# A change to a kernel

A Trainium2 kernel in raw Bass for eight cores. Each change is traced through the code before it is run; then its result is given, and at the end why.

## The inputs

From the reference program:

~~~python
D_MODEL = 1024
BATCH = 1
SEQ = 1024
DEPTH = 1
DEC_BATCH = 8
DEC_SEQ = 1
PAST_LEN = 8192
PAGE_SIZE = 128
CHUNK = 128
GM_HEADS = 8
GM_DIM = D_MODEL // 2 // GM_HEADS
GM_WIDTH = GM_HEADS * GM_DIM
N_HEADS = 8
KV_HEADS = 2
HEAD_DIM = 64
GROUP = N_HEADS // KV_HEADS
WINDOW = 128
ATT_BLOCK = 128
ROPE_THETA = 10000.0
Q_WIDTH = N_HEADS * HEAD_DIM
KV_WIDTH = KV_HEADS * HEAD_DIM
D_FF = 3 * D_MODEL
CONV_W = 3
EPS = 1e-6
IN_WIDTH = 2 * GM_WIDTH + Q_WIDTH + 2 * KV_WIDTH + 2 * D_MODEL
kernel_name = 'hybrid_gmlp_swa_sink_convffn_step'
_drawn_inputs = setup_inputs
def setup_inputs(seed: int = 0) -> dict:
    key = jax.random.key(seed)
    ks = jax.random.split(key, 24)
    f32 = jnp.float32
    w_buf = min(WINDOW, PAST_LEN)
    nrm = lambda k, shape, s: jax.random.normal(k, shape, f32) * s
    return {
        'x_prompt': nrm(ks[0], (BATCH, SEQ, D_MODEL), 1.0),
        'x_sample': nrm(ks[1], (DEC_BATCH, DEC_SEQ, D_MODEL), 1.0),
        'cache_swa_k': nrm(ks[2], (DEPTH, DEC_BATCH, w_buf, KV_HEADS, HEAD_DIM), 1.0),
        'cache_swa_v': nrm(ks[3], (DEPTH, DEC_BATCH, w_buf, KV_HEADS, HEAD_DIM), 1.0),
        'state_ffn_conv': nrm(ks[4], (DEPTH, DEC_BATCH, CONV_W - 1, 2 * D_FF), 1.0),
        'g_mix': 1.0 + nrm(ks[5], (DEPTH, D_MODEL), 0.05),
        'w_in': nrm(ks[6], (DEPTH, D_MODEL, IN_WIDTH), D_MODEL ** -0.5),
        'ln_v_g': 1.0 + nrm(ks[7], (DEPTH, GM_WIDTH), 0.05),
        'ln_v_b': nrm(ks[8], (DEPTH, GM_WIDTH), 0.02),
        'w_s': nrm(ks[9], (DEPTH, GM_HEADS, CHUNK, CHUNK), CHUNK ** -0.5),
        'b_s': 1.0 + nrm(ks[10], (DEPTH, GM_HEADS, CHUNK), 0.1),
        'sinks': nrm(ks[11], (DEPTH, N_HEADS), 0.5),
        'w_pa': nrm(ks[12], (DEPTH, GM_WIDTH, D_MODEL), GM_WIDTH ** -0.5),
        'w_pb': nrm(ks[13], (DEPTH, Q_WIDTH, D_MODEL), Q_WIDTH ** -0.5),
        'w_o': nrm(ks[14], (DEPTH, D_MODEL, D_MODEL), D_MODEL ** -0.5),
        'g_ffn': 1.0 + nrm(ks[15], (DEPTH, D_MODEL), 0.05),
        'w_up': nrm(ks[16], (DEPTH, D_MODEL, 2 * D_FF), D_MODEL ** -0.5),
        'conv_w': nrm(ks[17], (DEPTH, CONV_W, 2 * D_FF), CONV_W ** -0.5),
        'conv_b': nrm(ks[18], (DEPTH, 2 * D_FF), 0.02),
        'w_down': nrm(ks[19], (DEPTH, D_FF, D_MODEL), D_FF ** -0.5),
        'g_final': 1.0 + nrm(ks[20], (D_MODEL,), 0.05),
    }
def setup_inputs(seed=0):
    import zlib
    import numpy as np
    out = dict(_drawn_inputs(seed))
    spreads = {}
    factors = {'ln_v_b': 2.959, 'sinks': 8.0, 'conv_b': 3.944}
    for name, (base, spread) in spreads.items():
        noise = np.random.default_rng([zlib.crc32(name.encode()), seed]).standard_normal(out[name].shape)
        drawn = base * np.exp(spread * noise) if base else spread * noise
        out[name] = __import__('jax').numpy.asarray(drawn.astype(out[name].dtype))
    for name, factor in factors.items():
        out[name] = (out[name] * factor).astype(out[name].dtype)
    return out
~~~

## The kernel

This version passes the check below. Parts that the changes do not touch are left out, as marked.

~~~python
import numpy as np
import concourse.bass as bass
from concourse import mybir
F32 = mybir.dt.float32
F16 = mybir.dt.float16
ALU = mybir.AluOpType
ACT = mybir.ActivationFunctionType
AX = mybir.AxisListType
CORES = 8
P = 128
D = 1024
SEQ = 1024
HALO = 2
EX = HALO + 1
T = P + EX
S = T - 1
TP = P + HALO
TK = T + P
KT = D // P
GMW = 512
HEADS, KVH, HD = 8, 2, 64
GRP = HEADS // KVH
SCALE = HD ** -0.5
DFF = 3 * D
NPAIR = DFF // P
EPS = 1e-6
MASKED = -1.0e30
ER = EX * HEADS
CH = 2 * KT * P
NW = 7
NH = 6
W_UP, X_UP = 256.0, 16.0
# ... lines 33 to 47 stand in the diff
EARLY, MOST = 10, 2
LATE = 22
def build(nc, x_own, x_prev, w_all, cols, rope, eye, lnv, ws_t, ws_ex, bs_t, mask, mask_ex, sink_rows, sink_ex,
          k_cache, v_cache, conv_par, conv_state,
          y, k_prompt, v_prompt, gm_prompt, gm_sample, k_sample, v_sample, v_new, conv_new):
    def sb(name, shape, dt=F32):
        return nc.alloc_sbuf_tensor(name, shape, dt)
    def sem(name):
        return nc.alloc_semaphore(name)
    W = sb("W", [P, NW, CH])
    Wh, Wl = sb("Wh", [P, NH, CH], F16), sb("Wl", [P, NH, CH], F16)
    X = sb("X", [P, KT, T])
    H = sb("H", [P, KT, T])
    Hh, Hl = sb("Hh", [P, KT, T], F16), sb("Hl", [P, KT, T], F16)
    ssum = sb("ssum", [P, TK])
# ... lines 63 to 69 stand in the diff
    band, bandE = sb("band", [P, 2 * P]), sb("bandE", [ER, T + P])
    Qz, Pe = sb("Qz", [P, EX, HEADS]), sb("Pe", [ER, T + P])
    PTe, PTx = sb("PTe", [P, 2, ER]), sb("PTx", [EX, ER])
    Kc, Vc = sb("Kc", [P, P + 1]), sb("Vc", [P, P])
    snk, snE = sb("snk", [P, 2, HEADS]), sb("snE", [ER, 2])
    mx, nm, sm, es, ri = (sb(n, [P, KVH, GRP]) for n in ("mx", "nm", "sm", "es", "ri"))
    stE = sb("stE", [ER, 6])
    bst, mv, lnr = sb("bst", [P, 2, 6]), sb("mv", [P, 2, 2]), sb("lnr", [P, 3, 2])
    vn, vnE = sb("vn", [P, GMW]), sb("vnE", [EX, GMW])
    wsE = sb("wsE", [EX, HEADS, EX])
    YB = sb("YB", [P, GRP, T])
# ... lines 81 to 85 left out
    size = lambda *n: (4 * int(np.prod(n)) + 31) // 32 * 32
    at = lambda name, shape, offset, dt=F32: nc.alloc_sbuf_tensor_at(name, shape, dt, offset=offset)
    R_X = base
    Xp, MG = at("Xp", [P, KT, P], R_X), at("MG", [P, KT, T], R_X)
    R_H0 = R_X + size(KT, T)
    H0, sig, sq = at("H0", [P, KT, TK], R_H0), at("sig", [P, 2 * KT, T], R_H0), at("sq", [P, KT, T], R_H0)
    R_Q = R_H0 + size(2 * KT, T)
    Q, Qsw = at("Q", [P, GRP, T], R_Q), at("Qsw", [P, GRP, T], R_Q + size(GRP, T))
    H1 = at("H1", [P, KT, T], R_Q)
# ... lines 95 to 100 stand in the diff
    PT = at("PT", [P, KVH, 2, GRP * P], R_A + size(16, P))
    R_B = R_A + size(32, P)
    lnvb = at("lnvb", [P, 2, GMW], R_B)
    ws = at("ws", [P, HEADS, P], R_B + size(2, GMW))
    R_C = R_B + size(2, GMW) + size(HEADS, P)
    gvT, bs, U, YA = (at(n, [P, 4, T], R_C + i * size(4, T)) for i, n in enumerate(("gvT", "bs", "U", "YA")))
    MGh, MGl = (at(n, [P, KT, T], R_A + i * size(KT, T), F16) for i, n in enumerate(("MGh", "MGl")))
# ... lines 108 to 113 left out
    PS = nc.alloc_psum_tensor("PS", [P, 8, 512], F32)
    PH = PS[:, :, :].rearrange("p b (h c) -> p b h c", h=2)
    def half(b, h, c0=0, c1=T):
        return PS[:, b, 256 * h + c0:256 * h + c1]
    def blk(b):
        return slice(b * P, (b + 1) * P)
    rows_of = (slice(0, HD), slice(HD, P))
    w_in = [sem(f"w_in{i}") for i in range(NW)]
    x_in = [sem("x_in0"), sem("x_in1"), sem("x_in2")]
    cols_in, eye_in, rope_in, band_in, sink_in, cache_in = (
        sem("cols_in"), sem("eye_in"), sem("rope_in"), sem("band_in"), sem("sink_in"), sem("cache_in"))
    lnv_in, ws_in, bs_in, conv_in = sem("lnv_in"), sem("ws_in"), sem("bs_in"), sem("conv_in")
    stored = sem("stored")
    w0_in = sem("w0_in")
    hi_done, lo_done, w_used = sem("hi_done"), sem("lo_done"), sem("w_used")
# ... lines 129 to 134 stand in the diff
    qz_rdy, kc_rdy, s_done, masked, nm_done, esin_done, exp_done, es_done, pn_done, pt_done, pt_rdy, pv_done, yb_rdy = (
        sem("qz_rdy"), sem("kc_rdy"), sem("s_done"), sem("masked"), sem("nm_done"), sem("esin_done"), sem("exp_done"),
        sem("es_done"), sem("pn_done"), sem("pt_done"), sem("pt_rdy"), sem("pv_done"), sem("yb_rdy"))
    se_done, maskedE, nmE_done, expE_done, pnE_done, ptE_done, ptE_rdy, pvE_done, ybE_rdy = (
        sem("se_done"), sem("maskedE"), sem("nmE_done"), sem("expE_done"), sem("pnE_done"), sem("ptE_done"),
        sem("ptE_rdy"), sem("pvE_done"), sem("ybE_rdy"))
    gv_rdy, gvt_done, lnv_done, lns_done, vn_rdy, tri_done, mix_done, ya_mix, u_rdy, ya_rdy, y_hi, ys_rdy = (
        sem("gv_rdy"), sem("gvt_done"), sem("lnv_done"), sem("lns_done"), sem("vn_rdy"), sem("tri_done"),
        sem("mix_done"), sem("ya_mix"), sem("u_rdy"), sem("ya_rdy"),
        sem("y_hi"), sem("ys_rdy"))
    th_done, mb_done, ma_done, mg_rdy, mg_hi, ms_rdy, x1_rdy, h1_rdy = (
        sem("th_done"), sem("mb_done"), sem("ma_done"), sem("mg_rdy"), sem("mg_hi"), sem("ms_rdy"),
        sem("x1_rdy"), sem("h1_rdy"))
    z_dve, z_act, cs_done, c0_done, tap1_done, conv_done, gelu_done, gt_done, g_hi, g_rdy, cnew_done, cq_rdy = (
        sem("z_dve"), sem("z_act"), sem("cs_done"), sem("c0_done"), sem("tap1_done"), sem("conv_done"),
        sem("gelu_done"), sem("gt_done"), sem("g_hi"), sem("g_rdy"), sem("cnew_done"), sem("cq_rdy"))
# ... lines 151 to 160 left out
    assert all(c in part for c in range(C_PB, C_O))
# ... lines 162 to 166 left out
    def back(c):
        return BACK if c in part else 1.0
# ... lines 169 to 175 left out
    def _(sp):
        def load_w(c):
            if c >= NW:
                old = c - NW
                sp.wait_ge(*((lo_done, part[old] + 1) if old in part else (w_used, old + 1)))
            sp.dma_start(W[:, c % NW, :], w_all[c]).then_inc(w_in[c % NW], 16)
        def load_x(i):
            sp.dma_start(X[:, 4 * i:4 * i + 4, :], x_own[:, 4 * i:4 * i + 4, :]).then_inc(x_in[i], 16)
        load_x(0)
# ... lines 185 to 212 stand in the diff
        sp.wait_ge(v_ev, 1)
        sp.dma_start(v_prompt, Vt[:, 0:P]).then_inc(stored, 16)
        sp.wait_ge(kc_rdy, 1)
        sp.dma_start(k_sample, Kc[:, 1:P + 1]).then_inc(stored, 16)
        sp.wait_ge(cache_in, 32)
        sp.dma_start(v_sample, Vc[:, :]).then_inc(stored, 16)
        sp.wait_ge(v_rdy, 1)
        sp.dma_start(v_new, VE[EX - 1:EX, :]).then_inc(stored, 16)
        sp.wait_ge(vn_rdy, 2)
        sp.dma_start(gm_prompt, vn[:, :]).then_inc(stored, 16)
        sp.dma_start(gm_sample, vnE[EX - 1:EX, :]).then_inc(stored, 16)
        for c in range(20, CHUNKS):
            load_w(c)
        sp.wait_ge(cnew_done, NPAIR + 1)
        sp.dma_start(conv_new, cnew[:, :, :, :]).then_inc(stored, 16)
# ... lines 228 to 232 left out
    def _(act):
        A = nc.scalar.activation
        n_hi = [0]
        def split_hi(n=1, used=CHUNKS):
            for _ in range(min(n, room(used) - n_hi[0])):
                s = n_hi[0]
                c = SPLIT[s]
                act.wait_ge(w_in[c % NW], 16 * (c // NW + 1))
                if s >= NH:
                    act.wait_ge(w_used, SPLIT[s - NH] + 1)
                A(Wh[:, s % NH, :], W[:, c % NW, :], ACT.Copy, scale=W_UP).then_inc(hi_done, 1)
                n_hi[0] += 1
        def split_hi_until(c, used):
            split_hi(max(0, min(MOST, split_until(c) - n_hi[0])), used)
        def norm_root(n, c):
            act.wait_ge(v_done, n)
            A(root[:, c], var[:, c], ACT.Sqrt).then_inc(root_done, 1)
        def split_h(n):
            act.wait_ge(h_rdy, n)
            A(Hh[:, :, :], H[:, :, :], ACT.Copy, scale=X_UP).then_inc(h_hi, 1)
        act.dma_start(colsb[:, :, :], cols).then_inc(cols_in, 16)
        for i in range(2):
            act.wait_ge(x_in[i], 16)
            A(sq1[:, 4 * i:4 * i + 4, 0:T], X[:, 4 * i:4 * i + 4, :], ACT.Square).then_inc(sq_done, 1)
# ... lines 257 to 263 stand in the diff
            return last
# ... lines 265 to 295 stand in the diff
                .then_inc(th_done, 1)
        def probs(g):
            act.wait_ge(pt_done, g + 1)
            A(PT[:, g, :, :], PS[:, 1 + 2 * g:3 + 2 * g, :], ACT.Copy).then_inc(pt_rdy, 1)
        def attended(g):
# ... lines 301 to 321 stand in the diff
            split_hi(MERGE_SPLITS[i])
            act.wait_ge(mg_rdy, i + 1)
            A(MGh[:, 2 * i:2 * i + 2, :], MG[:, 2 * i:2 * i + 2, :], ACT.Copy, scale=X_UP * MERGED).then_inc(mg_hi, 1)
        for i in range(4):
            split_hi(O_HI_SPLITS[i])
            act.wait_ge(x1_rdy, i + 1)
            A(sq[:, 2 * i:2 * i + 2, 0:T], X[:, 2 * i:2 * i + 2, :], ACT.Square).then_inc(sq_done, 1)
# ... lines 329 to 332 left out
        def conv0(j):
            if j >= NCC:
                act.wait_ge(gt_done, j - NCC + 1)
            if j >= UNNORMED:
                act.wait_ge(w_used, C_UP + j + 1)
                A(z[:, j % NCC, :, :], PH[:, up_bank(j), :, 0:T], ACT.Copy, scale=back(C_UP + j)).then_inc(z_act, 1)
            act.wait_ge(*z_of(j))
            for s in range(2):
                last = A(cc[:, j % NCC, s, :], z[:, j % NCC, s, :], ACT.Identity, scale=cpar[:, j, s, 2:3],
                         bias=cpar[:, j, s, 3:4])
# ... lines 343 to 378 left out
    def _(dve):
        V = nc.vector
        TT, STT, TS = V.tensor_tensor, V.scalar_tensor_tensor, V.tensor_scalar
        link = Link(dve, dve_step)
        n_lo = [0]
        def split_lo(n=1, used=CHUNKS):
            for _ in range(min(n, room(used) - n_lo[0])):
                s = n_lo[0]
                dve.wait_ge(hi_done, s + 1)
                STT(Wl[:, s % NH, :], W[:, SPLIT[s] % NW, :], W_UP, Wh[:, s % NH, :], ALU.mult, ALU.subtract)\
                    .then_inc(lo_done, 1)
                n_lo[0] += 1
        def split_lo_until(c, used):
            split_lo(max(0, min(MOST, split_until(c) - n_lo[0])), used)
        def newton(v, s, t, out, steps_sem, steps):
            link(V.reciprocal(t, v))
            dve.wait_ge(steps_sem, steps)
            link(TT(t, t, s, ALU.mult))
            link(STT(s, s, -0.5, t, ALU.mult, ALU.mult))
            return STT(out, s, 1.5, t, ALU.add, ALU.mult)
        def norm_mean(n, c, bank):
            dve.wait_ge(stat_done, n)
            TS(var[:, c], PS[:, bank, c], 1.0 / D, EPS, ALU.mult, ALU.add).then_inc(v_done, 1)
        def norm_rstd(n, c):
            dve.wait_ge(v_done, n)
            newton(var[:, c], root[:, c], tmp[:, c], rstd[:, c], root_done, n).then_inc(rstd_rdy, 1)
            dve.wait_ge(rstd_rdy, n)
        def rstd_over(n):
            return rstd[:, 0:T].unsqueeze(1).broadcast_to([P, n, T])
        def split_h(n):
            dve.wait_ge(h_hi, n)
            STT(Hl[:, :, :], H[:, :, :], X_UP, Hh[:, :, :], ALU.mult, ALU.subtract).then_inc(hs_rdy, 1)
        def merged_lo(i):
            t = slice(2 * i, 2 * i + 2)
            dve.wait_ge(mg_hi, i + 1)
            STT(MGl[:, t, :], MG[:, t, :], X_UP * MERGED, MGh[:, t, :], ALU.mult, ALU.subtract).then_inc(ms_rdy, 1)
        V.memset(ones[:, :], 1.0).then_inc(ones_set, 1)
        link(V.memset(mv[:, :, :], 1.0))
# ... lines 417 to 474 stand in the diff
                                              accum_out=mx[:, g, r:r + 1])
            last.then_inc(masked, 1)
            dve.wait_ge(masked, g + 1)
# ... lines 478 to 483 stand in the diff
        link(V.tensor_reduce(stE[:, 0:1], Pe[:, :], AX.X, ALU.max))
        link(STT(stE[:, 1:2], stE[:, 0:1], -SCALE, snE[:, 0:1], ALU.mult, ALU.min))
        TT(stE[:, 2:3], stE[:, 1:2], snE[:, 1:2], ALU.add).then_inc(nmE_done, 1)
        for g in range(KVH):
            dve.wait_ge(exp_done, g + 1)
            dve.wait_ge(es_done, g + 1)
            link(TT(ri[:, g, :], sm[:, g, :], es[:, g, :], ALU.add))
            link(V.reciprocal(ri[:, g, :], ri[:, g, :]))
# ... lines 492 to 515 stand in the diff
        V.tensor_copy(PTx[:, :], PS[0:EX, 5, 2 * ER:3 * ER]).then_inc(ptE_rdy, 1)
        split_lo(GATE_LO_SPLITS[3])
        dve.wait_ge(pvE_done, 1)
        for g in range(KVH):
            last = V.tensor_copy(YB[rows_of[g], :, P:T],
                                 PS[rows_of[g], 2, 0:ER].rearrange("p (e h) -> p h e", h=HEADS)
# ... lines 522 to 539 stand in the diff
        TT(cq[:, :, :], cq[:, :, :], cnew[:, :, :, 0], ALU.add).then_inc(cq_rdy, 1)
        V.tensor_copy(cnew[:, :, :, 5], cst[:, :, :, 1]).then_inc(cnew_done, 1)
# ... lines 542 to 550 stand in the diff
            if i % 2 == 0:
                dve.wait_ge(w_used, C_PB + i // 2 + 1)
                dve.wait_ge(th_done, 2 + i)
            STT(MG[:, 2 * i:2 * i + 2, :], sig[:, 2 * i:2 * i + 2, :], 1.0, PH[:, i, :, 0:T], ALU.add, ALU.mult)\
                .then_inc(mb_done, 1)
        for i in range(2):
            split_lo(PA_SPLITS[i])
            dve.wait_ge(w_used, C_PA + i + 1)
# ... lines 559 to 633 left out
    def _(pe):
        MM = nc.tensor.matmul
        TR = nc.tensor.transpose
        def wait_w(c):
            pe.wait_ge(*((lo_done, part[c] + 1) if c in part else (w_in[c % NW], 16 * (c // NW + 1))))
        def whole(c, i, out, x, first, last):
            return MM(out, W[:, c % NW, blk(i)], x, start=first, stop=last)
        def parts(c, i, out, x_hi, x_lo, first, last):
            s = part[c] % NH
            MM(out, Wh[:, s, blk(i)], x_hi, start=first, stop=False)
            MM(out, Wh[:, s, blk(i)], x_lo, start=False, stop=False)
            return MM(out, Wl[:, s, blk(i)], x_hi, start=False, stop=last)
        def pair(c, bank, x, x_hi=None, x_lo=None, ready=None):
            wait_w(c)
            for h in range(2):
                for k in range(KT):
                    if ready and h == 0:
                        pe.wait_ge(*ready(k))
                    ends = k == 0, k == KT - 1
                    if c in part:
                        last = parts(c, h * KT + k, half(bank, h), x_hi[:, k, :], x_lo[:, k, :], *ends)
                    else:
                        last = whole(c, h * KT + k, half(bank, h), x(k), *ends)
# ... lines 657 to 717 stand in the diff
            pair(c, 6 + i % 2, own, Hh, Hl)
        def probs(g):
            pe.wait_ge(pn_done, g + 1)
            for kt in range(2):
                for r in range(GRP):
# ... lines 723 to 759 stand in the diff
                if i % 2 == 0:
                    wait_w(c)
                for h in range(2):
                    for k in range(4):
                        n = 8 * (i % 2) + 4 * h + k
                        ends = k == 0, k == 3
                        if c in part:
                            last = parts(c, n, half(b0 + i, h), x_hi[:, k, :], x_lo[:, k, :], *ends)
                        else:
# ... lines 769 to 778 stand in the diff
            if i == 1:
                pe.wait_ge(ms_rdy, 4)
            pair(C_O + i, i, lambda k: MG[:, k, :], MGh, MGl, (lambda k: (mg_rdy, k // 2 + 1)) if i == 0 else None)
        for j in range(NPAIR):
            if j >= 7:
                pe.wait_ge(*z_of(j - 7))
            if j < UNNORMED:
                pair(C_UP + j, up_bank(j), lambda k: H1[:, k, :], ready=(lambda k: (h1_rdy, k + 1)) if j == 0 else None)
            else:
                if j == UNNORMED:
                    pe.wait_ge(h_rdy, 2)
                if C_UP + j in part:
# ... lines 791 to 797 stand in the diff
                n = m * NPAIR + k
                c = C_DN + n // 16
                if m == 0:
                    pe.wait_ge(g_rdy, k + 1)
                ends = k == 0, k == NPAIR - 1
# ... lines 803 to 807 left out
        for m in range(0, KT, 2):
# ... lines 809 to 811 left out
            down(m, range(0, 16)).then_inc(w_used, 1)
            wait_w(c + 1)
            down(m + 1, range(0, 8))
            if m == 0:
                down(m, range(16, LATE))
                wait_w(c + 2)
                down(m + 1, range(8, LATE))
                down(m, range(LATE, NPAIR)).then_inc(w_used, 1)
                down(m + 1, range(LATE, NPAIR)).then_inc(w_used, 1)
            else:
# ... lines 822 to 828 stand in the diff
    block_cm.__exit__(None, None, None)
def tiles_of(w):
    K, N = w.shape
    return w.reshape(K // P, P, N // P, P).transpose(2, 1, 0, 3)
def chunks_of(tiles):
# ... lines 834 to 836 left out
def kernel(**inputs):
# ... lines 838 to 841 left out
    w_in = a["w_in"][0]
    o_q = 2 * GMW
    o_k = o_q + HEADS * HD
    o_v = o_k + KVH * HD
    o_ga = o_v + KVH * HD
    o_gb = o_ga + D
    head_order = [h for r in range(GRP) for h in (r, GRP + r)]
    rows_b = np.concatenate([np.arange(h * HD, (h + 1) * HD) for h in head_order])
# ... lines 850 to 856 stand in the diff
    cols = np.stack([a["g_mix"][0], a["g_ffn"][0], a["g_final"]]).reshape(3, KT, P).transpose(2, 0, 1)
    half = HD // 2
    inv = (10000.0 ** (-np.arange(half) / half)).astype(f)
    i = np.arange(P)
    w_s, b_s, sinks = a["w_s"][0], a["b_s"][0], a["sinks"][0]
    ws_ex = np.zeros((EX, HEADS, EX), f)
# ... lines 863 to 866 left out
    bs = np.concatenate([b_s, b_s[:, 0:HALO], b_s[:, 0:1]], axis=1)
# ... lines 868 to 887 left out
    for c in range(CORES):
        halo = xp[P * (c + 1):P * (c + 1) + HALO] if c < CORES - 1 else np.zeros((HALO, D), f)
        before = xp[P * (c - 1):P * c] if c else np.zeros((P, D), f)
        pos = np.concatenate([np.arange(P * c, P * c + TP), [8192], np.arange(P * (c - 1), P * c)]).astype(f)
        ang = (pos[:, None] * inv[None, :]).astype(f)
        cos = np.tile(np.cos(ang).astype(f).T, (4, 1))
        sin = np.sin(ang).astype(f).T
# ... lines 895 to 897 left out
        own = {
# ... lines 899 to 921 left out
    last = o[-1]
# ... lines 923 to 930 left out
~~~

## The check

Each version is built for the chip and then run in the instruction-level simulator with its race detector on. The run must end, and the outputs must be finite and agree with the reference within bounds. A version can fail by a data race, a semaphore race, a deadlock, NaN or inf, wrong values, a read of memory that it has not written, or a refusal by the build. The simulator fills memory that was never written with NaN and refuses most reads of bytes that still belong to an earlier tile.

## Change 1, to the kernel above

~~~diff
--- before.py
+++ after.py
@@ -33,15 +33,17 @@
 BACK = 1 / (W_UP * X_UP)
 MERGED = BACK / 2
 WARM_UP = 10
-C_Q, C_KV, C_GV, C_U, C_GB, C_GA = 0, 2, 3, 5, 7, 11
+C_Q, C_GV, C_KV, C_U, C_GB, C_GA = 0, 2, 4, 5, 7, 11
 C_PB, C_PA, C_O, C_UP, C_DN = 15, 17, 19, 23, 47
 CHUNKS = C_DN + 12
 NCC = 3
 UNNORMED = 3
 UP_WHOLE = (0, 1, 2, 5, 8, 10, 14, 17, 19, 21, 23)
-WHOLE = tuple(range(C_U)) + (C_U + 1, C_GB, C_O) + tuple(C_UP + j for j in UP_WHOLE)
+GATE_WHOLE = (3, 5, 7)
+WHOLE = tuple(range(C_KV)) + tuple(C_GB + i for i in GATE_WHOLE) + (C_O,) + tuple(C_UP + j for j in UP_WHOLE)
 SPLIT = [c for c in range(CHUNKS) if c not in WHOLE]
-GATE_HI_SPLITS, GATE_LO_SPLITS = (2, 2, 0, 2, 3, 1, 0, 0, 2), (2, 0, 3, 1, 1, 2, 2)
+GATE_HI_SPLITS = (0, 1, 1, 1, 1, 1, 1, 2)
+SOFTMAX_LO_SPLITS, GATE_LO_SPLITS = (1, 0), (0, 1, 1, 1, 1, 1, 1)
 MERGE_SPLITS, PB_SPLITS, PA_SPLITS = (2, 0, 0, 0), (0, 1, 0, 0), (0, 0)
 O_HI_SPLITS, O_LO_SPLITS = (0, 0, 0, 1, 1), (1, 1, 0, 0, 1)
 UP_HI_LEAD, UP_LO_LEAD, DOWN_LEAD = 5, 4, 9
@@ -63,7 +65,7 @@
     var, root, tmp, rstd = sb("var", [P, TK]), sb("root", [P, TK]), sb("tmp", [P, TK]), sb("rstd", [P, TK])
     colsb = sb("colsb", [P, 3, KT])
     ident, ones, warm = sb("ident", [P, P]), sb("ones", [P, P]), sb("warm", [P, 1])
-    ropesb = sb("ropesb", [P, 2, TK])
+    ropesb, ropeq = sb("ropesb", [P, 2, TK]), sb("ropeq", [P, 2, T])
     K, Ksw = sb("K", [P, 2 * T]), sb("Ksw", [P, TK])
     Vt = sb("Vt", [P, TK])
     V2, VE = sb("V2", [P, 2, P]), sb("VE", [EX, P])
@@ -95,6 +97,8 @@
     R_S = R_Q + size(KT, T)
     YBh, YBl, YAh, YAl = (at(n, [P, 4, T], R_S + i * size(2, T), F16)
                           for i, n in enumerate(("YBh", "YBl", "YAh", "YAl")))
+    Hph, Hpl = at("Hph", [P, KT, P], R_S, F16), at("Hpl", [P, KT, P], R_S + size(KT // 2, P), F16)
+    assert 2 * size(KT // 2, P) <= 4 * size(2, T)
     R_A = R_S + 4 * size(2, T)
     sq1 = at("sq1", [P, KT, TK], R_A)
     Pm = at("Pm", [P, KVH, GRP, 2 * P], R_A)
@@ -129,6 +133,8 @@
     ones_set, sq_done, ss_done, stat_done, v_done, root_done, h0_rdy, rstd_rdy, h_rdy, h_hi, hs_rdy = (
         sem("ones_set"), sem("sq_done"), sem("ss_done"), sem("stat_done"), sem("v_done"), sem("root_done"),
         sem("h0_rdy"), sem("rstd_rdy"), sem("h_rdy"), sem("h_hi"), sem("hs_rdy"))
+    gp_rdy, hp_rdy, hp_hi, hps_rdy, rq_rdy = (
+        sem("gp_rdy"), sem("hp_rdy"), sem("hp_hi"), sem("hps_rdy"), sem("rq_rdy"))
     q_cos, q_swap, q_rdy, k_cos, k_swap, k_rdy, v_ev, vt_done, v_rdy = (
         sem("q_cos"), sem("q_swap"), sem("q_rdy"), sem("k_cos"), sem("k_swap"), sem("k_rdy"), sem("v_ev"),
         sem("vt_done"), sem("v_rdy"))
@@ -185,28 +191,30 @@
         sp.dma_start(W[:, 0, 0:CH // 2], w_all[0, :, 0:CH // 2]).then_inc(w0_in, 16)
         load_x(1)
         sp.dma_start(W[:, 0, CH // 2:CH], w_all[0, :, CH // 2:CH]).then_inc(w_in[0], 16)
+        sp.dma_start(Xp[:, :, :], x_prev).then_inc(x_in[2], 16)
         load_w(1)
         load_w(2)
-        sp.dma_start(Xp[:, :, :], x_prev).then_inc(x_in[2], 16)
         sp.dma_start(ropesb[:, :, :], rope).then_inc(rope_in, 16)
+        load_w(3)
+        load_w(4)
         sp.dma_start(ident[:, :], eye).then_inc(eye_in, 16)
-        load_w(3)
+        load_w(5)
+        sp.dma_start(lnvb[:, :, :], lnv).then_inc(lnv_in, 16)
         for dst, src in ((band, mask), (bandE, mask_ex)):
             sp.dma_start(dst[:, :], src).then_inc(band_in, 16)
         sp.dma_start(snk[:, :, :], sink_rows).then_inc(sink_in, 16)
         sp.dma_start(snE[:, :], sink_ex).then_inc(sink_in, 16)
         sp.dma_start(Kc[:, 0:P], k_cache).then_inc(cache_in, 16)
         sp.dma_start(Vc[:, :], v_cache).then_inc(cache_in, 16)
-        load_w(4)
-        sp.dma_start(lnvb[:, :, :], lnv).then_inc(lnv_in, 16)
-        load_w(5)
+        load_w(6)
         sp.dma_start(ws[:, :, :], ws_t).then_inc(ws_in, 16)
         sp.dma_start(wsE[:, :, :], ws_ex).then_inc(ws_in, 16)
         sp.dma_start(bs[:, :, :], bs_t).then_inc(bs_in, 16)
-        load_w(6)
+        for c in range(7, 9):
+            load_w(c)
         sp.dma_start(cpar[:, :, :, :], conv_par).then_inc(conv_in, 16)
         sp.dma_start(cst[:, :, :, :], conv_state).then_inc(conv_in, 16)
-        for c in range(7, 20):
+        for c in range(9, 20):
             load_w(c)
         sp.wait_ge(k_rdy, 1)
         sp.dma_start(k_prompt, K[:, 0:P]).then_inc(stored, 16)
@@ -257,7 +265,12 @@
         norm_root(1, slice(0, T))
         act.wait_ge(x_in[2], 16)
         A(sq1[:, :, T:TK], Xp[:, :, :], ACT.Square).then_inc(sq_done, 1)
+        act.wait_ge(cols_in, 16)
+        for k in range(KT):
+            last = A(H0[:, k, T:TK], Xp[:, k, :], ACT.Copy, scale=colsb[:, 0, k:k + 1])
+        last.then_inc(gp_rdy, 1)
         norm_root(2, slice(T, TK))
+        split_h(1)
         def swap(dst, src_rows):
             for i in range(4):
                 last = A(dst(slice(32 * i, 32 * i + 32)), src_rows(slice(32 * (i ^ 1), 32 * (i ^ 1) + 32)), ACT.Copy)
@@ -265,31 +278,23 @@
         act.wait_ge(w_used, C_Q + 2)
         swap(lambda r: Qsw[r, :, :],
              lambda r: PH[r, 0:2, :, 0:T].rearrange("p b h c -> p (b h) c")).then_inc(q_swap, 1)
+        act.wait_ge(hp_rdy, 1)
+        A(Hph[:, :, :], H0[:, :, T:TK], ACT.Copy, scale=X_UP).then_inc(hp_hi, 1)
+        split_hi(2)
+        act.wait_ge(w_used, C_GV + 2)
+        A(gvT[:, :, :], PH[:, 4:6, :, 0:T].rearrange("p b h c -> p (b h) c"), ACT.Gelu_apprx_tanh).then_inc(gv_rdy, 1)
+        split_hi()
         act.wait_ge(w_used, C_KV + 1)
         swap(lambda r: Ksw[r, :], lambda r: PS[r, 2, 0:TK]).then_inc(k_swap, 1)
-        split_h(1)
+        A(Vt[:, :], PS[:, 3, 0:TK], ACT.Copy, scale=back(C_KV)).then_inc(v_ev, 1)
         split_hi()
-        act.wait_ge(w_used, C_GV + 2)
-        A(gvT[:, :, :], PH[:, 4:6, :, 0:T].rearrange("p b h c -> p (b h) c"), ACT.Gelu_apprx_tanh).then_inc(gv_rdy, 1)
-        for g in range(KVH):
-            act.wait_ge(nm_done, g + 1)
-            for r in range(GRP):
-                last = A(Pm[:, g, r, :], Pm[:, g, r, :], ACT.Exp, scale=SCALE, bias=nm[:, g, r:r + 1],
-                         accum_out=sm[:, g, r:r + 1])
-            last.then_inc(exp_done, 1)
-            act.wait_ge(esin_done, g + 1)
-            A(es[:, g, :], es[:, g, :], ACT.Exp).then_inc(es_done, 1)
-        act.wait_ge(nmE_done, 1)
-        A(Pe[:, :], Pe[:, :], ACT.Exp, scale=SCALE, bias=stE[:, 1:2], accum_out=stE[:, 3:4])
-        A(stE[:, 4:5], stE[:, 2:3], ACT.Exp).then_inc(expE_done, 1)
         for i in range(2):
             act.wait_ge(w_used, C_U + i + 1)
             A(U[:, 2 * i:2 * i + 2, :], PH[:, 6 + i, :, 0:T], ACT.Gelu_apprx_tanh, scale=back(C_U + i))\
                 .then_inc(u_rdy, 1)
-            if i == 0:
-                split_hi(GATE_HI_SPLITS[0])
         act.wait_ge(lnv_done, 1)
         A(lnr[:, 1, :], lnr[:, 0, :], ACT.Sqrt).then_inc(lns_done, 1)
+        split_hi()
         def gate(i):
             act.wait_ge(w_used, C_GB + i + 1)
             A(sig[:, 2 * i:2 * i + 2, :], PH[:, 6 + i % 2, :, 0:T], ACT.Tanh, scale=0.5 * back(C_GB + i))\
@@ -301,21 +306,36 @@
             act.wait_ge(pv_done, g + 1)
             r = rows_of[g]
             A(YB[r, :, 0:P], PS[r, g, :].rearrange("p (r t) -> p r t", r=GRP), ACT.Copy).then_inc(yb_rdy, 1)
-        for i in range(KT):
+        def softmax(g):
+            act.wait_ge(nm_done, g + 1)
+            for r in range(GRP):
+                last = A(Pm[:, g, r, :], Pm[:, g, r, :], ACT.Exp, scale=SCALE, bias=nm[:, g, r:r + 1],
+                         accum_out=sm[:, g, r:r + 1])
+            last.then_inc(exp_done, 1)
+            act.wait_ge(esin_done, g + 1)
+            A(es[:, g, :], es[:, g, :], ACT.Exp).then_inc(es_done, 1)
+        softmax(0)
+        gate(0)
+        softmax(1)
+        act.wait_ge(nmE_done, 1)
+        A(Pe[:, :], Pe[:, :], ACT.Exp, scale=SCALE, bias=stE[:, 1:2], accum_out=stE[:, 3:4])
+        A(stE[:, 4:5], stE[:, 2:3], ACT.Exp).then_inc(expE_done, 1)
+        split_hi(GATE_HI_SPLITS[0])
+        for i in range(1, KT):
             gate(i)
-            if i < KVH:
-                probs(i)
-            if i == 2:
+            if i <= KVH:
+                probs(i - 1)
+            if i == 3:
                 attended(0)
                 attended(1)
-            if i == 4:
+            if i == 5:
+                act.wait_ge(ya_rdy, 1)
+                A(YAh[:, :, :], YA[:, :, :], ACT.Copy, scale=X_UP).then_inc(y_hi, 1)
+            if i == 6:
                 act.wait_ge(yb_rdy, 2)
                 act.wait_ge(ybE_rdy, 1)
                 A(YBh[:, :, :], YB[:, :, :], ACT.Copy, scale=X_UP).then_inc(y_hi, 1)
-            if i == 6:
-                act.wait_ge(ya_rdy, 1)
-                A(YAh[:, :, :], YA[:, :, :], ACT.Copy, scale=X_UP).then_inc(y_hi, 1)
-            split_hi(GATE_HI_SPLITS[i + 1])
+            split_hi(GATE_HI_SPLITS[i])
         act.wait_ge(ones_set, 1)
         A(warm[:, :], ones[:, 0:1], ACT.Sqrt)
         for i in range(4):
@@ -417,58 +437,68 @@
         link(V.memset(lnr[:, :, :], 1.0))
         link(V.memset(Qz[:, :, :], 0.0))
         dve.wait_ge(cols_in, 16)
-        for k in range(KT):
-            if k % 4 == 0:
-                dve.wait_ge(x_in[k // 4], 16)
-            TS(H0[:, k, 0:T], X[:, k, :], colsb[:, 0, k:k + 1], None, ALU.mult).then_inc(h0_rdy, 1)
-        dve.wait_ge(sq_done, 2)
-        V.tensor_reduce(ssum[:, 0:T], sq1[:, :, 0:T].rearrange("p k t -> p t k"), AX.X, ALU.add).then_inc(ss_done, 1)
+        for i in range(2):
+            t = slice(4 * i, 4 * i + 4)
+            dve.wait_ge(x_in[i], 16)
+            TT(H0[:, t, 0:T], X[:, t, :], colsb[:, 0, t].unsqueeze(2).broadcast_to([P, 4, T]), ALU.mult)\
+                .then_inc(h0_rdy, 1)
         norm_mean(1, slice(0, T), 7)
         norm_rstd(1, slice(0, T))
-        dve.wait_ge(x_in[2], 16)
-        for k in range(KT):
-            TS(H0[:, k, T:TK], Xp[:, k, :], colsb[:, 0, k:k + 1], None, ALU.mult).then_inc(h0_rdy, 1)
-        dve.wait_ge(h0_rdy, KT)
+        dve.wait_ge(h0_rdy, 2)
         TT(H[:, :, :], H0[:, :, 0:T], rstd_over(KT), ALU.mult).then_inc(h_rdy, 1)
-        dve.wait_ge(sq_done, 3)
-        V.tensor_reduce(ssum[:, T:TK], sq1[:, :, T:TK].rearrange("p k t -> p t k"), AX.X, ALU.add).then_inc(ss_done, 1)
         norm_mean(2, slice(T, TK), 6)
         norm_rstd(2, slice(T, TK))
+        dve.wait_ge(gp_rdy, 1)
+        TT(H0[:, :, T:TK], H0[:, :, T:TK], rstd[:, T:TK].unsqueeze(1).broadcast_to([P, KT, P]), ALU.mult)\
+            .then_inc(hp_rdy, 1)
+        split_h(1)
         dve.wait_ge(rope_in, 16)
-        link(TT(ropesb[:, :, :], ropesb[:, :, :], rstd[:, :].unsqueeze(1).broadcast_to([P, 2, TK]), ALU.mult))
-        cos, sin = (ropesb[:, i:i + 1, 0:T].broadcast_to([P, GRP, T]) for i in range(2))
+        TT(ropeq[:, :, :], ropesb[:, :, 0:T], rstd_over(2), ALU.mult).then_inc(rq_rdy, 1)
+        dve.wait_ge(hp_rdy, 1)
+        dve.wait_ge(hp_hi, 1)
+        STT(Hpl[:, :, :], H0[:, :, T:TK], X_UP, Hph[:, :, :], ALU.mult, ALU.subtract).then_inc(hps_rdy, 1)
+        cos, sin = (ropeq[:, i:i + 1, :].broadcast_to([P, GRP, T]) for i in range(2))
+        dve.wait_ge(rq_rdy, 1)
         dve.wait_ge(q_swap, 1)
         TT(Q[:, :, :], PH[:, 0:2, :, 0:T].rearrange("p b h c -> p (b h) c"), cos, ALU.mult).then_inc(q_cos, 1)
         link(TT(Qsw[:, :, :], Qsw[:, :, :], sin, ALU.mult))
         dve.wait_ge(q_cos, 1)
         TT(Q[:, :, :], Q[:, :, :], Qsw[:, :, :], ALU.add).then_inc(q_rdy, 1)
-        dve.wait_ge(w_used, C_KV + 1)
-        TT(Vt[:, :], PS[:, 3, 0:TK], rstd[:, :], ALU.mult).then_inc(v_ev, 1)
-        dve.wait_ge(k_swap, 1)
-        TT(K[:, 0:TK], PS[:, 2, 0:TK], ropesb[:, 0, :], ALU.mult).then_inc(k_cos, 1)
-        link(TT(Ksw[:, :], Ksw[:, :], ropesb[:, 1, :], ALU.mult))
-        dve.wait_ge(k_cos, 1)
-        TT(K[:, 0:TK], K[:, 0:TK], Ksw[:, :], ALU.add).then_inc(k_rdy, 1)
         dve.wait_ge(q_rdy, 1)
         for g in range(KVH):
             last = V.tensor_copy(Qz[rows_of[g], :, GRP * g:GRP * g + GRP],
                                  Q[rows_of[g], :, P:T].rearrange("p r e -> p e r"))
         last.then_inc(qz_rdy, 1)
+        split_lo(2)
+        dve.wait_ge(k_swap, 1)
+        STT(K[:, 0:TK], PS[:, 2, 0:TK], back(C_KV), ropesb[:, 0, :], ALU.mult, ALU.mult).then_inc(k_cos, 1)
+        link(STT(Ksw[:, :], Ksw[:, :], back(C_KV), ropesb[:, 1, :], ALU.mult, ALU.mult))
+        dve.wait_ge(k_cos, 1)
+        TT(K[:, 0:TK], K[:, 0:TK], Ksw[:, :], ALU.add).then_inc(k_rdy, 1)
         dve.wait_ge(k_rdy, 1)
         dve.wait_ge(cache_in, 32)
         V.tensor_copy(Kc[:, P:P + 1], K[:, S:T]).then_inc(kc_rdy, 1)
-        split_h(1)
         split_lo()
-        dve.wait_ge(vt_done, 1)
-        V.tensor_copy(V2[:, :, :].rearrange("p a c -> p (a c)"), PS[:, 0, 0:2 * P])
-        V.tensor_copy(VE[:, :], PS[0:EX, 0, 2 * P:3 * P]).then_inc(v_rdy, 1)
+        dve.wait_ge(gvt_done, 1)
+        for i, (n, bank) in enumerate(((P, 0), (EX, 5))):
+            link(V.bn_stats(bst[0:n, i, :], PS[0:n, bank, :]))
+            link(V.bn_aggr(mv[0:n, i, :], bst[0:n, i, :]))
+        TS(lnr[:, 0, :], mv[:, :, 1], EPS, None, ALU.add).then_inc(lnv_done, 1)
+        split_lo()
+        dve.wait_ge(lnv_done, 1)
+        link(newton(lnr[:, 0, :], lnr[:, 1, :], lnr[:, 2, :], lnr[:, 2, :], lns_done, 1))
+        dve.wait_ge(lnv_in, 16)
+        for i, (n, bank, v) in enumerate(((P, 0, vn), (EX, 5, vnE))):
+            link(TS(v[:, :], PS[0:n, bank, :], mv[0:n, i, 0:1], lnr[0:n, 2, i:i + 1], ALU.subtract, ALU.mult))
+            link(TT(v[:, :], v[:, :], lnvb[0:n, 0, :], ALU.mult))
+            TT(v[:, :], v[:, :], lnvb[0:n, 1, :], ALU.add).then_inc(vn_rdy, 1)
         dve.wait_ge(sink_in, 32)
         link(TS(snk[:, 0, :], snk[:, 0, :], -1.0, None, ALU.mult))
         link(TS(snE[:, 0:1], snE[:, 0:1], -1.0, None, ALU.mult))
         dve.wait_ge(band_in, 32)
+        dve.wait_ge(s_done, 1)
         for g in range(KVH):
             heads = slice(GRP * g, GRP * g + GRP)
-            dve.wait_ge(s_done, g + 1)
             for r in range(GRP):
                 last = V.tensor_tensor_reduce(out=Pm[:, g, r, :], in0=PH[:, 1 + 2 * g + r // 2, r % 2, :],
                                               in1=band[:, :], scale=1.0, scalar=-3.0e38, op0=ALU.add, op1=ALU.max,
@@ -478,6 +508,10 @@
             STT(nm[:, g, :], mx[:, g, :], -SCALE, snk[:, 0, heads], ALU.mult, ALU.min).then_inc(nm_done, 1)
             dve.wait_ge(nm_done, g + 1)
             TT(es[:, g, :], nm[:, g, :], snk[:, 1, heads], ALU.add).then_inc(esin_done, 1)
+        split_lo(SOFTMAX_LO_SPLITS[0])
+        dve.wait_ge(vt_done, 1)
+        V.tensor_copy(V2[:, :, :].rearrange("p a c -> p (a c)"), PS[:, 0, 0:2 * P])
+        V.tensor_copy(VE[:, :], PS[0:EX, 0, 2 * P:3 * P]).then_inc(v_rdy, 1)
         dve.wait_ge(se_done, 1)
         TT(Pe[:, :], PS[0:ER, 5, 0:T + P], bandE[:, :], ALU.add).then_inc(maskedE, 1)
         dve.wait_ge(maskedE, 1)
@@ -492,24 +526,21 @@
             for r in range(GRP):
                 last = TS(Pm[:, g, r, :], Pm[:, g, r, :], ri[:, g, r:r + 1], None, ALU.mult)
             last.then_inc(pn_done, 1)
+            split_lo(SOFTMAX_LO_SPLITS[1])
         dve.wait_ge(expE_done, 1)
         link(TT(stE[:, 5:6], stE[:, 3:4], stE[:, 4:5], ALU.add))
         link(V.reciprocal(stE[:, 5:6], stE[:, 5:6]))
         TS(Pe[:, :], Pe[:, :], stE[:, 5:6], None, ALU.mult).then_inc(pnE_done, 1)
-        dve.wait_ge(gvt_done, 1)
-        for i, (n, bank) in enumerate(((P, 0), (EX, 5))):
-            link(V.bn_stats(bst[0:n, i, :], PS[0:n, bank, :]))
-            link(V.bn_aggr(mv[0:n, i, :], bst[0:n, i, :]))
-        TS(lnr[:, 0, :], mv[:, :, 1], EPS, None, ALU.add).then_inc(lnv_done, 1)
         split_lo(GATE_LO_SPLITS[0])
-        dve.wait_ge(lnv_done, 1)
-        link(newton(lnr[:, 0, :], lnr[:, 1, :], lnr[:, 2, :], lnr[:, 2, :], lns_done, 1))
         split_lo(GATE_LO_SPLITS[1])
-        dve.wait_ge(lnv_in, 16)
-        for i, (n, bank, v) in enumerate(((P, 0, vn), (EX, 5, vnE))):
-            link(TS(v[:, :], PS[0:n, bank, :], mv[0:n, i, 0:1], lnr[0:n, 2, i:i + 1], ALU.subtract, ALU.mult))
-            link(TT(v[:, :], v[:, :], lnvb[0:n, 0, :], ALU.mult))
-            TT(v[:, :], v[:, :], lnvb[0:n, 1, :], ALU.add).then_inc(vn_rdy, 1)
+        dve.wait_ge(bs_in, 16)
+        dve.wait_ge(mix_done, 1)
+        TT(YA[:, :, 0:P], PS[:, 3, :].rearrange("p (a t) -> p a t", a=4), bs[:, :, 0:P], ALU.add)
+        TT(YA[:, :, P:T], PS[:, 4, 0:4 * EX].rearrange("p (a t) -> p a t", a=4), bs[:, :, P:T], ALU.add)\
+            .then_inc(ya_mix, 1)
+        dve.wait_ge(ya_mix, 1)
+        dve.wait_ge(u_rdy, 2)
+        TT(YA[:, :, :], YA[:, :, :], U[:, :, :], ALU.mult).then_inc(ya_rdy, 1)
         split_lo(GATE_LO_SPLITS[2])
         dve.wait_ge(ptE_done, 1)
         V.tensor_copy(PTe[:, :, :].rearrange("p a r -> p (a r)"), PS[:, 5, 0:2 * ER])
@@ -522,18 +553,6 @@
                                  [:, GRP * g:GRP * g + GRP, :])
         last.then_inc(ybE_rdy, 1)
         split_lo(GATE_LO_SPLITS[4])
-        dve.wait_ge(bs_in, 16)
-        dve.wait_ge(mix_done, 1)
-        for e in range(2):
-            r = rows_of[e]
-            TT(YA[r, :, 0:P], PS[r, 3:5, :].rearrange("p b (a e t) -> p (b a) e t", a=2, e=2)[:, :, e, :],
-               bs[r, :, 0:P], ALU.add)
-            last = TT(YA[r, :, P:T], PS[r, 5, 0:8 * EX].rearrange("p (a e t) -> p a e t", a=4, e=2)[:, :, e, :],
-                      bs[r, :, P:T], ALU.add)
-        last.then_inc(ya_mix, 1)
-        dve.wait_ge(ya_mix, 1)
-        dve.wait_ge(u_rdy, 2)
-        TT(YA[:, :, :], YA[:, :, :], U[:, :, :], ALU.mult).then_inc(ya_rdy, 1)
         dve.wait_ge(conv_in, 32)
         link(TT(cq[:, :, :], cpar[:, :, :, 0], cst[:, :, :, 0], ALU.mult))
         link(TT(cnew[:, :, :, 0], cpar[:, :, :, 1], cst[:, :, :, 1], ALU.mult))
@@ -542,9 +561,9 @@
         def branch_lo(i, whole, hi, lo):
             dve.wait_ge(y_hi, i + 1)
             STT(lo[:, :, :], whole[:, :, :], X_UP, hi[:, :, :], ALU.mult, ALU.subtract).then_inc(ys_rdy, 1)
-        branch_lo(0, YB, YBh, YBl)
+        branch_lo(0, YA, YAh, YAl)
         split_lo(GATE_LO_SPLITS[5])
-        branch_lo(1, YA, YAh, YAl)
+        branch_lo(1, YB, YBh, YBl)
         split_lo(GATE_LO_SPLITS[6])
         for i in range(4):
             split_lo(PB_SPLITS[i])
@@ -657,61 +676,60 @@
             last.then_inc(w_used, 1)
         own = lambda k: H[:, k, :]
         gained = lambda k: H0[:, k, 0:T]
+        def squares(n, ks, bank, c):
+            for k in ks:
+                last = MM(PS[:, bank, c], ones[:, :], sq1[:, k, c], start=k == 0, stop=k == KT - 1)
+            if KT - 1 in ks:
+                last.then_inc(stat_done, 1)
         pe.wait_ge(ones_set, 1)
         for _ in range(WARM_UP):
             MM(PS[:, 5, 0:P], ones[:, :], ones[:, :], start=True, stop=True)
+        pe.wait_ge(sq_done, 1)
+        squares(1, range(0, 4), 7, slice(0, T))
+        pe.wait_ge(sq_done, 2)
+        squares(1, range(4, KT), 7, slice(0, T))
         pe.wait_ge(w0_in, 16)
         for h in range(2):
             if h:
                 wait_w(C_Q)
             for k in range(KT):
-                pe.wait_ge(h0_rdy, k + 1)
+                pe.wait_ge(h0_rdy, k // 4 + 1)
                 last = whole(C_Q, h * KT + k, half(0, h), gained(k), k == 0, k == KT - 1)
         last.then_inc(w_used, 1)
-        pe.wait_ge(ss_done, 1)
-        MM(PS[:, 7, 0:T], ones[:, :], ssum[:, 0:T], start=True, stop=True).then_inc(stat_done, 1)
+        pe.wait_ge(sq_done, 3)
+        squares(2, range(KT), 6, slice(T, TK))
         pair(C_Q + 1, 1, gained)
-        wait_w(C_KV)
-        for first_k, c in ((1, slice(0, T)), (KT + 1, slice(T, TK))):
-            for h in range(2):
-                for k in range(KT):
-                    pe.wait_ge(h0_rdy, first_k + k)
-                    last = whole(C_KV, h * KT + k, PS[:, 2 + h, c], H0[:, k, c], k == 0, k == KT - 1)
-                if first_k > 1 and h == 0:
-                    pe.wait_ge(ss_done, 2)
-                    MM(PS[:, 6, T:TK], ones[:, :], ssum[:, T:TK], start=True, stop=True).then_inc(stat_done, 1)
-        last.then_inc(w_used, 1)
         pe.wait_ge(h_rdy, 1)
         for i in range(2):
             pair(C_GV + i, 4 + i, own)
+        wait_w(C_KV)
+        pe.wait_ge(hs_rdy, 1)
+        for h in range(2):
+            for k in range(KT):
+                parts(C_KV, h * KT + k, PS[:, 2 + h, 0:T], Hh[:, k, :], Hl[:, k, :], k == 0, k == KT - 1)
+        pe.wait_ge(hps_rdy, 1)
+        for h in range(2):
+            for k in range(KT):
+                last = parts(C_KV, h * KT + k, PS[:, 2 + h, T:TK], Hph[:, k, :], Hpl[:, k, :], k == 0, k == KT - 1)
+        last.then_inc(w_used, 1)
+        pe.wait_ge(v_done, 2)
+        pair(C_U, 6, own, Hh, Hl)
         pe.wait_ge(eye_in, 16)
+        pe.wait_ge(q_rdy, 1)
+        pe.wait_ge(gv_rdy, 1)
+        for a in range(4):
+            TR(PS[:, 0, blk(a)], gvT[:, a, 0:P], ident[:, :])
+        for a in range(4):
+            last = TR(PS[0:EX, 5, blk(a)], gvT[:, a, P:T], ident[:, :])
+        last.then_inc(gvt_done, 1)
+        pair(C_U + 1, 7, own, Hh, Hl)
+        pe.wait_ge(k_rdy, 1)
         pe.wait_ge(v_ev, 1)
-        pe.wait_ge(q_rdy, 1)
-        TR(PS[:, 0, blk(0)], Vt[:, 0:P], ident[:, :])
-        TR(PS[:, 0, blk(1)], Vt[:, T:TK], ident[:, :])
-        TR(PS[0:EX, 0, blk(2)], Vt[:, P:T], ident[:, :]).then_inc(vt_done, 1)
-        pe.wait_ge(k_rdy, 1)
-        for g in range(KVH):
-            if g == 1:
-                pe.wait_ge(gv_rdy, 1)
-            for r in range(GRP):
+        for r in range(GRP):
+            for g in range(KVH):
                 last = MM(PH[:, 1 + 2 * g + r // 2, r % 2, :], Q[rows_of[g], r, 0:P],
                           K[rows_of[g], :].rearrange("p (a c) -> p a c", a=2)[:, :, 0:P], start=True, stop=True)
-            last.then_inc(s_done, 1)
-        pe.wait_ge(qz_rdy, 1)
-        pe.wait_ge(kc_rdy, 1)
-        qz = Qz[:, :, :].rearrange("p e h -> p (e h)")
-        MM(PS[0:ER, 5, 0:T], qz, K[:, 0:T], start=True, stop=True)
-        MM(PS[0:ER, 5, T:T + P], qz, Kc[:, 0:P], start=True, stop=True).then_inc(se_done, 1)
-        pe.wait_ge(hs_rdy, 1)
-        for i in range(2):
-            pair(C_U + i, 6 + i, own, Hh, Hl)
-        pe.wait_ge(v_rdy, 1)
-        pe.wait_ge(maskedE, 1)
-        for a in range(4):
-            TR(PS[:, 0, blk(a)], gvT[:, a, 0:P], ident[:, :])
-            last = TR(PS[0:EX, 5, blk(a)], gvT[:, a, P:T], ident[:, :])
-        last.then_inc(gvt_done, 1)
+        last.then_inc(s_done, 1)
         def gate(i):
             c = C_GB + i
             pe.wait_ge(*((u_rdy, i + 1) if i < 2 else (th_done, i - 1)))
@@ -723,37 +741,49 @@
                     last = TR(PS[:, 1 + 2 * g + kt, blk(r)], Pm[:, g, r, blk(kt)], ident[:, :])
             last.then_inc(pt_done, 1)
         gate(0)
+        pe.wait_ge(vn_rdy, 2)
+        TR(PS[:, 0, blk(0)], Vt[:, 0:P], ident[:, :])
+        TR(PS[:, 0, blk(1)], Vt[:, T:TK], ident[:, :])
+        TR(PS[0:EX, 0, blk(2)], Vt[:, P:T], ident[:, :]).then_inc(vt_done, 1)
+        pe.wait_ge(qz_rdy, 1)
+        pe.wait_ge(kc_rdy, 1)
+        qz = Qz[:, :, :].rearrange("p e h -> p (e h)")
+        MM(PS[0:ER, 5, 0:T], qz, K[:, 0:T], start=True, stop=True)
+        MM(PS[0:ER, 5, T:T + P], qz, Kc[:, 0:P], start=True, stop=True).then_inc(se_done, 1)
+        gate(1)
         probs(0)
-        gate(1)
+        gate(2)
         probs(1)
-        gate(2)
-        for g in range(KVH):
-            pe.wait_ge(pt_rdy, g + 1)
-            if g == 0:
-                pe.wait_ge(vn_rdy, 1)
-            for kt in range(2):
-                last = MM(PS[:, g, :], V2[:, kt, :], PT[:, g, kt, :], start=kt == 0, stop=kt == 1)
-            last.then_inc(pv_done, 1)
         gate(3)
+        pe.wait_ge(pt_rdy, 2)
+        pe.wait_ge(v_rdy, 1)
+        for kt in range(2):
+            for g in range(KVH):
+                last = MM(PS[rows_of[g], g, :], V2[:, kt, HD * g:HD * g + HD], PT[:, g, kt, :],
+                          start=kt == 0, stop=kt == 1)
+        last.then_inc(pv_done, 2)
+        pe.wait_ge(tri_done, 1)
+        for a in range(4):
+            for e in range(2):
+                MM(PS[rows_of[e], 3, blk(a)], vn[:, HD * (2 * a + e):HD * (2 * a + e) + HD], ws[:, 2 * a + e, :],
+                   start=True, stop=True)
+        for a in range(4):
+            for e in range(2):
+                last = MM(PS[rows_of[e], 4, EX * a:EX * a + EX], vnE[:, HD * (2 * a + e):HD * (2 * a + e) + HD],
+                          wsE[:, 2 * a + e, :], start=True, stop=True)
+        last.then_inc(mix_done, 1)
+        gate(4)
         pe.wait_ge(pnE_done, 1)
-        pe.wait_ge(vn_rdy, 2)
         TR(PS[:, 5, 0:ER], Pe[:, 0:P], ident[0:ER, 0:ER])
         TR(PS[:, 5, ER:2 * ER], Pe[:, T:T + P], ident[0:ER, 0:ER])
         TR(PS[0:EX, 5, 2 * ER:3 * ER], Pe[:, P:T], ident[0:ER, 0:ER]).then_inc(ptE_done, 1)
-        gate(4)
+        gate(5)
         pe.wait_ge(ptE_rdy, 1)
         MM(PS[:, 2, 0:ER], V2[:, 0, :], PTe[:, 0, :], start=True, stop=False)
         MM(PS[:, 2, 0:ER], Vc[:, :], PTe[:, 1, :], start=False, stop=False)
         MM(PS[:, 2, 0:ER], VE[:, :], PTx[:, :], start=False, stop=True).then_inc(pvE_done, 1)
-        pe.wait_ge(tri_done, 1)
-        for a in range(4):
-            MM(PS[:, 3 + a // 2, 256 * (a % 2):256 * (a % 2) + 256], vn[:, blk(a)],
-               ws[:, 2 * a:2 * a + 2, :].rearrange("p h t -> p (h t)"), start=True, stop=True)
-            last = MM(PS[:, 5, 2 * EX * a:2 * EX * (a + 1)], vnE[:, blk(a)],
-                      wsE[:, 2 * a:2 * a + 2, :].rearrange("p h t -> p (h t)"), start=True, stop=True)
-        last.then_inc(mix_done, 1)
-        for i in range(5, KT):
-            gate(i)
+        gate(6)
+        gate(7)
         def branch(c0, b0, x, x_hi, x_lo):
             for i in range(4):
                 c = c0 + i // 2
@@ -769,10 +799,8 @@
                             last = whole(c, n, half(b0 + i, h), x[:, k, :], *ends)
                 if i % 2:
                     last.then_inc(w_used, 1)
-        pe.wait_ge(ys_rdy, 1)
-        pe.wait_ge(ya_mix, 1)
+        pe.wait_ge(ys_rdy, 2)
         branch(C_PB, 0, YB, YBh, YBl)
-        pe.wait_ge(ys_rdy, 2)
         pe.wait_ge(th_done, KT)
         branch(C_PA, 4, YA, YAh, YAl)
         for i in range(4):
@@ -791,7 +819,7 @@
                     pe.wait_ge(hs_rdy, 2)
                 pair(C_UP + j, up_bank(j), own, Hh, Hl)
             if j == 0:
-                pe.wait_ge(ss_done, 3)
+                pe.wait_ge(ss_done, 1)
                 MM(PS[:, 7, 0:T], ones[:, :], ssum[:, 0:T], start=True, stop=True).then_inc(stat_done, 1)
         def down(m, ks):
             for k in ks:
@@ -822,7 +850,7 @@
                 down(m, range(16, NPAIR)).then_inc(w_used, 1)
                 wait_w(c + 2)
                 down(m + 1, range(8, NPAIR)).then_inc(w_used, 1)
-        pe.wait_ge(ss_done, 4)
+        pe.wait_ge(ss_done, 2)
         MM(PS[:, 0, 0:T], ones[:, :], ssum[:, 0:T], start=True, stop=False)
         pe.wait_ge(sq_done, 3 + 4 + KT)
         MM(PS[:, 0, 0:T], ones[:, :], sq[:, KT - 1, :], start=False, stop=True).then_inc(stat_done, 1)
@@ -850,7 +878,7 @@
     up = tiles_of(a["w_up"][0])
     up = np.stack([up[:NPAIR], up[NPAIR:]], axis=1).reshape(2 * NPAIR, P, KT, P)
     w_all = np.concatenate([chunks_of(t) for t in (
-        tiles_of(w_in[:, o_q:o_k][:, rows_b]), tiles_of(w_in[:, o_k:o_ga]), tiles_of(w_in[:, GMW:2 * GMW]),
+        tiles_of(w_in[:, o_q:o_k][:, rows_b]), tiles_of(w_in[:, GMW:2 * GMW]), tiles_of(w_in[:, o_k:o_ga]),
         tiles_of(w_in[:, 0:GMW]), tiles_of(w_in[:, o_gb:]), tiles_of(w_in[:, o_ga:o_gb]),
         tiles_of(a["w_pb"][0][rows_b]), tiles_of(a["w_pa"][0]), tiles_of(a["w_o"][0]), up,
         tiles_of(a["w_down"][0]))], axis=0)
~~~

### Trace

1. Hunks in order.
- Constants: C_GV=2, C_KV=4. WHOLE becomes 0..3, 10, 12, 14, 19 and the up chunks. The split tuples are new.
- `ropeq` is added (1056 bytes per partition). `Hph`/`Hpl` lie at R_S. Five semaphores are added.
- SP: load order of `Xp`, weights, `lnvb`, masks.
- ACT: `gp_rdy` writes H0's previous columns. Hph, Vt evacuation, later softmax, new order of probs/attended/YA/YB.
- DVE: no ssum reduction in the first norm. H0 in two TTs, `hp_rdy`, `ropeq`, `Hpl`, scaled K, earlier layer norm, YA before YB.
- PE: `squares` into banks 7 and 6, KV by parts, reordered transposes, scores, gates, PV and mix. `ss_done` waits become 1 and 2.
- Host: `w_all` order.

2. Chunk order. The host concatenates Q (2 chunks), gv (2), KV (1), U (2), then gates, which gives 0, 2, 4, 5, 7. Below C_UP, SPLIT is 4,5,6,7,8,9,11,13,15,16,17,18,20,21,22. Twelve precede C_O, as before (5, 8..18), so later part indices are unchanged.

3. Space at R_S. Hph is 8·128·2 = 2048 bytes and so is Hpl, 4096 in all, against 4·1056 = 4224. The region's next writers are YAh (ACT, i=5) and the lo parts. ACT has by then waited `w_used, C_KV + 1`, and DVE has waited `k_swap`, so PE's reads are over.

4. First norm. Does anything wait in a ring? ACT raises `sq_done` to 2, PE runs squares(1) into bank 7, DVE `norm_mean(1)` raises v_done, ACT takes the root, and DVE writes H. ACT then raises sq_done to 3 and gp_rdy. PE, after C_Q, runs squares(2) into bank 6 columns 131..258. `h0_rdy` is 1 for k=0..3 and 2 for k=4..7, matching `k // 4 + 1`. No ring. `pe.wait_ge(v_done, 2)` protects bank 6 before C_U.

5. H0's previous columns. ACT writes them under gp_rdy, and DVE multiplies in place after gp_rdy and `rstd_rdy, 2`. ACT copies after hp_rdy, DVE forms Hpl after hp_hi, and PE reads after hps_rdy. `sig` overlays H0, but its first write waits a gate's w_used, which is behind all of these. `colsb` as a scale pointer on ACT is an allowed `[128,1]` operand.

6. Arithmetic. Q still comes from unnormalised H0, so `ropeq` carries rstd. K and V now use normalised parts, so raw `ropesb` and `back(C_KV)` are right. The swapped K copy is unscaled and receives the factor in its STT. V receives it in ACT's copy.

7. KV in banks 2 and 3: columns 0:131 finish before the second `start` clears bits in that bank. The Trainium skill's page on PSUM says the clear touches bits and not data, so the first group survives.

8. PE start-up counts. KV needs lo 1 and C_U lo 2 (`split_lo(2)`). C_U+1 needs lo 3, which follows kc_rdy; ACT's third hi follows gv_rdy and waits for nothing later. gvT transposes to banks 0 and 5 wait q_rdy and gv_rdy. Layer norm reads them, and `vn_rdy, 2` guards the Vt and se rewrites. Scores use banks 1..4 after q_rdy, gv_rdy, k_rdy and v_ev. The two row tiles (rows 0-63 and 64-127) go to banks 1/2 and 3/4, never one bank.

9. Pm overlays sq1. DVE writes Pm only after s_done, on a matmul issued after all squares. The skill's TensorE page says matmuls complete in program order, which settles that overlap.

10. Gates, by hand. hi is 5 after the lns split; gate(0) needs lo 4, gate(1) lo 5 (`SOFTMAX_LO_SPLITS[0]`). gate(2), chunk 9, needs lo 6. DVE gives it after pnE_done, with hi 6 following ACT's gate(1) and probs(0), both fed by PE before gate(2). gate(3) is whole. DVE then waits mix_done, and PE reaches mix without another lo. gate(4) needs lo 7, given after ya_rdy with hi 7 from i=2. gate(5) is whole, and gate(6) needs lo 8, given before DVE waits pvE_done, with hi 8 after attended. gate(7) is whole. This chain runs.

11. PV writes rows 0-63 of bank 0 and rows 64-127 of bank 1. The two groups interleave but are in different banks, so `start` of one cannot clear the other. Banks 0..4 are free by v_rdy and `pt_rdy, 2`. One matmul adds 2 to pv_done, so both attended waits follow both results. The skill's quick reference speaks of compute semaphores stepping by 1; `then_inc` takes an amount, and no printed rule refuses 2.

12. Mix: bank 3 holds heads by rows_of[e] and block a; bank 4 has 3 columns per a at 3a. The new `(a t)` reads match. The start partitions 0 and 64 are legal column tiles, each writing its own quadrants. K=128 goes to bank 3 and K=3 to bank 4, so row extents do not mix in a bank.

13. Branches: `ys_rdy, 2` follows YA's bank reads, ybE and YB's hi copy, which covers banks 0..5; th_done 8 covers 6 and 7. The lost `ya_mix` wait is implied by DVE order. PB needs lo 9 and 10, PA 11 and 12: DVE reaches 11 at `GATE_LO_SPLITS[6]` and 12 at PB i=1.

14. A count that moves: the old DVE total before PB was 1+11 = 12; now it is 5+6 = 11. With PB it is 12 rather than 13, while hi stays 13. The O chunks 20, 21 and 22 need lo 13, 14 and 15, and `O_LO_SPLITS = (1, 1, 0, 0, 1)` reaches 13, 14, 14, 14, 15. If the fifth entry is issued only after DVE waits for chunk 22's use, PE and DVE wait on each other. If it is issued before that wait, lo 15 arrives in time, since hi reaches 15 at `MERGE_SPLITS`. The DVE lines of the O phase are left out, so this stays undecided.

15. ss_done: two reductions and two early waits are removed, so FFN and final waits fall from 3 and 4 to 1 and 2. The wait `sq_done, 3 + 4 + KT` still fits three early increments.

16. Weighing. All visible orders, banks and counts close, and no certain fault was found. The riskiest printed access is Hph/Hpl under the YB/YA halves, closed by `act.wait_ge(w_used, C_KV + 1)`. The one serious doubt is the single lo split fewer before the O chunks, which would be a deadlock. The forecast is a pass, with that doubt kept in the number.

Verdict before the run: it passes the check (chance of passing: 60 in 100).

### Result

The version failed with a data race.

~~~text
RaceCondition: Single-core race (core 0)
WRITE(Hph_61) without proper synchronization with prior op WRITE(Qsw_55) which is Activation instruction #16, but this WRITE is only synchronized with Activation instructions through #14.
Prior Instruction I-258 : ACT Activation wait:S[w_used]>=2 out=[dt.float32@Qsw_55_set:[[524, 32], [1, 524]]] in=[dt.float32@PS_set+131072:[[4096, 32], [256, 4], [1, 131]], 0, 1, 0] func=ActivationFunctionType.Copy 
Current Instruction I-263 : ACT Activation wait:S[hp_rdy]>=1 out=[dt.float16@Hph_61_set:[[1024, 128], [1, 1024]]] in=[dt.float32@H0_51_set+131:[[2072, 128], [259, 8], [1, 128]], 0, 16, 0] func=ActivationFunctionType.Copy  update:S[hp_hi]++1
~~~

## Why change 1 failed

Another version passed the same check. Against the failing version (the hunks that bear on the fault; 2 others are left out):

~~~diff
--- before.py
+++ after.py
@@ -97,8 +97,8 @@
     R_S = R_Q + size(KT, T)
     YBh, YBl, YAh, YAl = (at(n, [P, 4, T], R_S + i * size(2, T), F16)
                           for i, n in enumerate(("YBh", "YBl", "YAh", "YAl")))
-    Hph, Hpl = at("Hph", [P, KT, P], R_S, F16), at("Hpl", [P, KT, P], R_S + size(KT // 2, P), F16)
-    assert 2 * size(KT // 2, P) <= 4 * size(2, T)
+    Hph, Hpl = (at(n, [P, KT, P], R_S + 64 + i * size(KT // 2, P), F16) for i, n in enumerate(("Hph", "Hpl")))
+    assert 64 + 2 * size(KT // 2, P) <= 4 * size(2, T)
     R_A = R_S + 4 * size(2, T)
     sq1 = at("sq1", [P, KT, TK], R_A)
     Pm = at("Pm", [P, KVH, GRP, 2 * P], R_A)
~~~

The new `Hph` overlaps the tail of `Qsw`. `size(4, T)` is 4·4·131 = 2096 bytes, rounded to 2112. `Qsw` starts at `R_Q + 2112` and ends at `R_Q + 4208`. `R_S = R_Q + size(KT, T)` adds 4192, which is already a multiple of 32. So `Hph` at `R_S` shares 16 bytes with `Qsw`: four floats, r = 3, columns 127 to 130.

ACT issues the swaps into `Qsw`, then waits `hp_rdy` and writes `Hph`. `hp_rdy` follows DVE's work on the second norm, so it orders only ACT work up to that norm (counting ACT's DMA as #1, the second root is #14 and the first swap is #16). Swap #16 is not covered, and the checker, by the message, wants a semaphore even within one engine.

The repair moves both buffers up by 64 bytes, so that `Hph` starts at `R_S + 64`, beyond the 16 bytes. This cures the overlap: 64 + 4096 = 4160, within 4224.

A chip would be harmed. The Trainium skill calls ScalarE's queue strict FIFO, and DVE waits `hp_hi` before `link(TT(Qsw[:, :, :], Qsw[:, :, :], sin, ALU.mult))`, so it multiplies fp16 bytes of `Hph` as floats. That product in turn overwrites the start of `Hph`, which the KV matmuls then read. No chip run shows it.

The trace in hindsight. Step 3 went wrong. "The region's next writers are YAh (ACT, i=5) and the lo parts" looked only for what comes after `Hph`, and missed even there DVE's in-place product on `Qsw`, which writes the first 16 bytes long before `YAh`. The sum of 4096 against 4224 tested only the region's far end. It was assumed that nothing earlier reaches past `R_S`. The printed `Qsw` at `R_Q + size(GRP, T)` and `R_S = R_Q + size(KT, T)` give 2112 + 2096 against 4192. In the kernel before the change the same 16 bytes belonged to `YBh`, which ACT writes only after `yb_rdy`, far behind DVE's last read of `Qsw`. The change gave those bytes a new and much earlier second tenant, `Hph`. Step 16 named the right buffers but closed them with a wait on PE's later reads, so its statement that all visible orders close was false.

Step 14's count (11 lo splits, formerly 12) is right, but the failing run stopped at the race, and no printed line settles the doubt it raised.

To carry over. When a new buffer is laid over a hand-placed region, compute the rounded end of the buffer placed just before the region's start, and find who still writes or reads those bytes at the new buffer's first write.
